# A change to a kernel

A Trainium2 kernel in Tile. Each change is traced through the code before it is run; then its result is given, and at the end why.

## The inputs

From the reference program:

~~~python
D_MODEL = 1024
BATCH = 1
SEQ = 256
DEPTH = 1
CHUNK = 64
M_HEADS = 4
M_HEAD_DIM = D_MODEL // M_HEADS
M_WIDTH = M_HEADS * M_HEAD_DIM
CONV_K = 4
SGU_BLOCK = 128
SGU_GROUPS = 4
SGU_WIDTH = D_MODEL
SGU_GROUP_DIM = SGU_WIDTH // SGU_GROUPS
D_FF = 2816
PROJ_SIZES = (M_WIDTH, M_WIDTH, M_WIDTH, M_WIDTH, M_HEADS, M_HEADS, 2 * SGU_WIDTH, D_MODEL, D_MODEL)
N_PROJ = 4 * M_WIDTH + 2 * M_HEADS + 2 * SGU_WIDTH + 2 * D_MODEL
RMS_EPS = 1e-6
LN_EPS = 1e-5
DEPTH_2 = 2
N_EVEN = (DEPTH_2 + 1) // 2
N_ODD = DEPTH_2 // 2
N_SUB = 3
FFN_RES = 0.5
D_FF_2 = ((8 * D_MODEL // 3 + 127) // 128) * 128
POOL_WINDOWS = (2, 4, 8, 16)
POOL_GROUPS = len(POOL_WINDOWS)
POOL_DIM = D_MODEL // 2
POOL_GROUP_DIM = POOL_DIM // POOL_GROUPS
D_SSM = D_MODEL
SSD_HEADDIM = 64
SSD_HEADS = D_SSM // SSD_HEADDIM
SSD_GROUPS = 2
D_STATE = 128
CONV_DIM = D_SSM + 2 * SSD_GROUPS * D_STATE
SSD_CHUNK = 128
IN_AB = POOL_DIM + D_SSM + CONV_DIM + SSD_HEADS
OUT_AB = POOL_DIM + D_SSM
def setup_inputs(seed=0):
    out = dict(first_inputs(seed))
    for name, value in second_inputs(seed + 1).items():
        if name != "x":
            out[name + "_2"] = value
    return out
def setup_inputs(seed=0):
    import zlib
    import numpy as np
    out = dict(_drawn_inputs(seed))
    spreads = {}
    factors = {'mlstm_conv_b': 8.0,
     'mlstm_b_igate': 8.0,
     'mlstm_head_norm_g': 4.352,
     'sgu_norm_g': 4.095,
     'sgu_norm_b': 8.0,
     'ffn2_norm_g': 3.075,
     'pool_scale_2': 7.122,
     'ssd_conv_b_2': 8.0,
     'ssd_d_2': 8.0,
     'ssd_norm_g_2': 4.354,
     'mla_q_norm_g_2': 8.0,
     'mla_kv_norm_g_2': 8.0}
    for name, (base, spread) in spreads.items():
        noise = np.random.default_rng([zlib.crc32(name.encode()), seed]).standard_normal(out[name].shape)
        drawn = base * np.exp(spread * noise) if base else spread * noise
        out[name] = __import__('jax').numpy.asarray(drawn.astype(out[name].dtype))
    for name, factor in factors.items():
        out[name] = (out[name] * factor).astype(out[name].dtype)
    return out
~~~

## The kernel

This version passes the check below. Parts that the changes do not touch are left out, as marked.

~~~python
from contextlib import ExitStack
import numpy as np
import concourse.bass as bass
import concourse.tile as tile
from concourse import mybir
F32 = mybir.dt.float32
F32R = mybir.dt.float32r
AF = mybir.ActivationFunctionType
ALU = mybir.AluOpType
PSUM = bass.MemoryType.PSUM
P = 128
D = 1024
# ... lines 13 to 28 stand in the diff
    def rows(c):
        return [("rows", wout, idx, k) for k in (2 * c, 2 * c + 1)]
    plan = []
    for c in range(NCH):
        plan += cols(c)
        if 0 < c < NCH - 2:
            plan += rows(c - 1)
    return plan + rows(NCH - 3) + rows(NCH - 2) + rows(NCH - 1)
# ... lines 37 to 41 left out
def _mix_plan():
# ... lines 43 to 53 left out
    return plan + [("rows", "w_mix_out", (0,), k) for k in range(8)]
def _ssd_plan():
    w = "ab_w_in_2"
    plan = _chunk(w, (0,), [(0, 512)])
    for c, tiles in enumerate(((8, 9, 10, 11, 0, 1, 2, 3), (4, 5, 6, 7))):
# ... lines 59 to 61 left out
    return plan + [("rows", "ab_w_out_2", (0,), k) for k in range(12)]
def _mla_plan():
# ... lines 64 to 74 left out
    return plan + [("rows", "mla_w_o_2", (0,), k) for k in range(8)]
STAGES = [
    ("ffn1", _ffn_plan("ffn1_w_in", "ffn1_w_out", (0,))),
# ... lines 78 to 88 left out
def _size(u):
    return D if u[0] == "rows" else u[5] * sum(b - a for a, b in u[3])
def _block(u, arrays):
    w = arrays[u[1]][u[2]]
    if u[0] == "rows":
        return w[u[3] * P:(u[3] + 1) * P]
    k, nk = u[4], u[5]
    rows = w[k * P:(k + nk) * P]
    cols = np.concatenate([rows[:, a:b] for a, b in u[3]], axis=1)
    return cols.reshape(nk, P, -1).transpose(1, 0, 2).reshape(P, -1)
# ... lines 99 to 101 left out
def pack_weights(units, arrays):
    total = sum(_size(u) for u in units) * P
    out = np.empty(total, np.float32)
    off = 0
    for grp in groups(len(units)):
        pair = [units[i] for i in grp]
        n = sum(_size(u) for u in pair)
        view = out[off:off + P * n].reshape(P, n)
# ... lines 110 to 115 left out
def pack_mod(a):
    return np.ascontiguousarray(
        a.reshape(2, D, 9, 8, P).transpose(0, 2, 3, 4, 1)).reshape(144, P, D)
def _pk(v):
    return np.ascontiguousarray(v.reshape(-1, P).T)
def _rep(v):
    return np.ascontiguousarray(np.broadcast_to(v.reshape(1, -1), (P, v.size)))
def _skinny(w):
    return np.ascontiguousarray(w.reshape(8, P, -1).transpose(1, 0, 2)).reshape(P, -1)
VEC = [
    ("g_ffn1", lambda a: _pk(a["ffn1_norm_g"]), 8),
# ... lines 127 to 130 left out
    ("mconv_w", lambda a: np.ascontiguousarray(
        a["mlstm_conv_w"][0].reshape(4, 16, P).transpose(2, 1, 0)).reshape(P, 64), 64),
    ("mconv_b", lambda a: _pk(a["mlstm_conv_b"]), 16),
    ("b_if", lambda a: np.concatenate([_rep(a["mlstm_b_igate"][0]), _rep(a["mlstm_b_fgate"][0])], axis=1), 8),
    ("b_s", lambda a: np.ascontiguousarray(a["sgu_b_s"][0].T), 4),
    ("w_if", lambda a: _skinny(a["w_mix_in"][0][:, MIX_IF:MIX_IF + 8]), 64),
    ("sconv_w", lambda a: np.ascontiguousarray(
        a["ssd_conv_w_2"][0].reshape(4, 12, P).transpose(2, 1, 0)).reshape(P, 48), 48),
# ... lines 139 to 148 left out
VOFF = {}
_o = 0
for _n, _f, _w in VEC:
    VOFF[_n] = (_o, _w)
    _o += _w
NVEC = _o
def pack_vec(a):
    return np.concatenate([f(a) for _, f, _ in VEC], axis=1)
def pack_rows(a):
    return np.stack([a["mlstm_head_norm_g"][0], a["sgu_norm_g"][0], a["sgu_norm_b"][0], a["final_norm_g"],
                     a["final_norm_g_2"], a["c_2"][0]])
def constants():
    ident = np.eye(P, dtype=np.float32)
    tri = np.triu(np.ones((P, P), np.float32))
    neg = np.triu(np.full((P, P), NEG, np.float32), 1)
    inv = (ROPE_THETA ** (-np.arange(0, 32, 2, dtype=np.float64) / 32)).astype(np.float32)
    band = np.zeros((P, 4, 3, P), np.float32)
    s = np.arange(S)[:, None]
    t = np.arange(S)[None, :]
    for g, win in enumerate((2, 4, 8, 16)):
        full = np.where((s <= t) & (s > t - win), 1.0 / np.minimum(t + 1.0, win), 0.0) - (s == t)
# ... lines 170 to 172 left out
    return ident, np.concatenate([tri, neg, _rep(inv)], axis=1), band.reshape(P, -1)
class Builder:
    RAW_BUFS = 3
    MAIN = 6
    LAG = 1
    LAGS = (2, 4, 5, 6)
    SLOTS = ((1, 1, 1, 2, 2),)
    AHEAD = 2
    NB = (7, 0, 6)
    PEND = 2
# ... lines 183 to 188 stand in the diff
    FFN_AT = (3, 2)
    SSD_HELD = 5
    SSD_FAST = 4
    SSD_GRANT = 2
    SSD_AT = {"d3": 4, "dec": 7, "pool": 4, "pool2": 6, "exp": (10, 11), "cb": 6, "mmul": (12, 14), "y1": (12, 19),
              "y2": (15, 20), "y3a": (13, 19), "y3b": (17, 21), "zpost": (18, 23), "ytr": (21, 26), "silu": 1, "xt": 3}
    def __init__(self, ctx, tc, aps, stages):
        self.tc, self.nc, self.ctx, self.aps = tc, tc.nc, ctx, aps
# ... lines 197 to 202 left out
        for gi, grp in enumerate(self.groups):
# ... lines 204 to 209 left out
        self.raws = {}
        self.next_raw = 0
        self.next_split = 0
        self.taken = 0
        self.freed = 0
        self.ready = {}
        self.where = {}
        self.main_free = self.MAIN
# ... lines 218 to 224 left out
        self.clock = 0
# ... lines 226 to 237 left out
        self.pend = None
        self.rstd = [None, None]
    def pool(self, name, bufs, space=None):
# ... lines 241 to 243 left out
    def slot(self, i, shape, dtype, name):
        return self.p_slot.tile(shape, dtype, tag="s%d" % i, name=name)
    def _load_raw(self):
        i = self.next_raw
        o, n = self.offs[i]
        t = self.p_raw.tile([P, 2 * D], F32, tag="raw", name="raw")
        self.nc.sync.dma_start(out=t[:, 0:n], in_=self.aps["wts"][o:o + P * n].rearrange("(p n) -> p n", p=P))
        self.raws[i] = t
        self.next_raw += 1
    def grant(self, slots):
        used = set(self.where.values()) | {w for _, w in self.recycle}
# ... lines 255 to 261 left out
    def _recycle(self, force=False):
        while self.recycle and (force or self.recycle[0][0] <= self.clock):
            w = self.recycle.pop(0)[1]
            if w is None:
                self.main_free += 1
            elif w in self.granted:
                self.extra_free.append(w)
    def _split_one(self):
        u = self.next_split
        gi, base, last = self.group_of[u]
        while self.next_raw <= gi:
            self._load_raw()
        n = _size(self.units[u])
        src = self.raws[gi][:, base:base + n]
        if self.main_free:
            self.main_free -= 1
            self.where[u] = None
            t = self.p_split.tile([P, 2, DP], F32R, tag="sp", name="sp")
        else:
            w = self.extra_free.pop(0)
            self.where[u] = w
            t = self.slot(w, [P, 2, DP], F32R, "sx") if w < 8 else None
        if t is None:
            hi, lo = (self.p_gate.tile([P, D], F32R, tag="gate", name="sg") for _ in range(2))
        else:
            a, b = SHIFT if self.units[u][0] == "cols" and self.units[u][5] == 8 else (0, 0)
            hi, lo = t[:, 0, a:a + D], t[:, 1, b:b + D]
        self.nc.scalar.activation(out=hi[:, 0:n], in_=src, func=AF.Copy)
        self.nc.vector.tensor_tensor(out=lo[:, 0:n], in0=src, in1=hi[:, 0:n], op=ALU.subtract)
        self.ready[u] = (hi, lo)
        self.next_split += 1
        if last:
            del self.raws[gi]
            while self.next_raw < len(self.offs) and len(self.raws) < self.RAW_BUFS:
                self._load_raw()
    def pump(self, most=99):
        while most and self.next_split < len(self.units) and (self.main_free or self.extra_free):
            self._split_one()
            most -= 1
    def take(self):
        u = self.taken
        while self.next_split <= u:
            if not (self.main_free or self.extra_free):
                self._recycle(True)
            self._split_one()
        self.taken += 1
        return self.ready.pop(u)
    def free(self):
        self.recycle.append((self.clock + self.LAG, self.where.pop(self.freed)))
        self.freed += 1
        self.tick()
    def tick(self):
        self.clock += 1
        self._recycle()
        if not self.paused:
            self.pump(1 if self.slow and self.next_split - self.taken >= 5 else 2)
# ... lines 318 to 323 left out
    def after(self, n, f):
        self.todo.append((self.clock + n, self.seq, f))
        self.seq += 1
    def run_due(self, force=False):
        while True:
            due = sorted(x for x in self.todo if force or x[0] <= self.clock)
# ... lines 330 to 333 left out
    def _mod_load(self):
        t = self.p_mraw.tile([P, D], F32, tag="mraw", name="mraw")
        self.nc.sync.dma_start(out=t, in_=self.aps["mod"][self.mod_next_raw])
# ... lines 337 to 341 left out
    def mod_one(self):
# ... lines 343 to 351 left out
        src = self.mod_raw.pop(i)
        acc = self.mod_acc
        nc.vector.scalar_tensor_tensor(out=src, in0=src, scalar=1.0, in1=self.c_act, op0=ALU.mult, op1=ALU.mult,
# ... lines 355 to 360 left out
    def mod_finish(self, seg, acc):
# ... lines 362 to 365 left out
        if part % 3 == 2:
# ... lines 367 to 371 left out
            self.after(4, fin)
# ... lines 373 to 377 left out
    def mod_bcast(self, seg, v):
        nc = self.nc
        g = self.p_gate.tile([P, D], F32, tag="gate", name="gate")
        for h in range(2):
            ps = self.tp()
            for j in range(4):
                k = 4 * h + j
                nc.tensor.transpose(ps[:, j * P:(j + 1) * P], v[:, k:k + 1].to_broadcast([P, P]), self.ident)
            nc.scalar.activation(out=g[:, h * 512:(h + 1) * 512], in_=ps, func=AF.Copy,
                                 scale=(1.0 if seg % 9 == 5 else 0.5))
        self.mod_gate[seg] = g
    def mod_need(self, seg):
        while self.mod_piece < (seg + 1) * 8:
# ... lines 391 to 396 stand in the diff
    def mm(self):
        return self.p_ps.tile([P, 512], F32, tag="mm", name="mm")
    def tp(self):
        return self.p_ps.tile([P, 512], F32, tag="tp", name="tp")
    def scr(self, name="scr"):
        return self.p_xn.tile([P, D], F32, tag="xn", name=name)
    def small(self, n, name="sm"):
        return self.p_small.tile([P, n], F32, tag="sm%d" % n, name=name)
    def rsqrt(self, src, n=1):
        out = self.small(n, "rs")
        self.nc.gpsimd.tensor_tensor(out=out, in0=src, in1=self.mhalf[:, 0:n], op=ALU.pow)
        return out
    def row_bc(self, i, out):
        self.nc.sync.dma_start(out=out, in_=self.aps["rows"][i].partition_broadcast(P))
    def row_gate(self, i):
        t = self.p_gate.tile([P, D], F32, tag="gate", name="row")
        self.row_bc(i, t)
        return t
    def mm3(self, out, ah, al, bh, bl, first, last):
        nc = self.nc
        nc.tensor.matmul(out, ah, bh, start=first, stop=False)
        nc.tensor.matmul(out, ah, bl, start=False, stop=False)
        nc.tensor.matmul(out, al, bh, start=False, stop=last)
    def setup(self):
        nc = self.nc
        self.p_const = self.pool("const", 1)
        self.p_misc = self.pool("misc", 1)
        self.p_raw = self.pool("rawp", self.RAW_BUFS)
        self.p_split = self.pool("split", self.MAIN)
        self.p_slot = self.pool("slot", 1)
        self.p_xT = self.pool("xT", 1)
        self.p_x = self.pool("x", 1)
        self.p_xn = self.pool("xn", 2)
        self.p_mraw = self.pool("mrawp", 3)
        self.p_gate = self.pool("gate", 3)
        self.p_vec = self.pool("mvec", 8)
# ... lines 433 to 464 stand in the diff
        nc = self.nc
        ss = self.small(2, "ss")
        for h in range(2):
            sl = slice(h * 512, (h + 1) * 512)
            nc.scalar.activation(out=junk[:, sl], in_=src[:, sl], func=AF.Square, scale=1.0 / 32.0,
                                 accum_out=ss[:, h:h + 1])
        ms = self.small(1, "ms")
        nc.vector.scalar_tensor_tensor(out=ms, in0=ss[:, 0:1], scalar=RMS_EPS, in1=ss[:, 1:2], op0=ALU.add,
                                       op1=ALU.add)
        return ms, ss
    def scaled(self, out, src, r):
        for h in range(2):
            sl = slice(h * 512, (h + 1) * 512)
            self.nc.vector.tensor_scalar(out=out[:, sl], in0=src[:, sl], scalar1=r, scalar2=None, op0=ALU.mult)
    def norm_a(self, t, nx, halves=(0, 1)):
        nc = self.nc
        x, fg = self.x[t], nx["end"]
        if nx["fold"]:
            return x
        if 0 in halves:
            self.stat = self.scr("xn"), self.small(2, "ss"), self.small(2, "sg")
        xn, ss, sg = self.stat
        for h in halves:
            sl = slice(h * 512, (h + 1) * 512)
            nc.scalar.activation(out=xn[:, sl], in_=x[:, sl], func=AF.Square, scale=1.0 / 32.0,
                                 accum_out=ss[:, h:h + 1])
            if fg is not None:
                nc.vector.tensor_tensor(out=x[:, sl], in0=x[:, sl], in1=fg[:, sl], op=ALU.mult)
                nc.scalar.activation(out=xn[:, sl], in_=x[:, sl], func=AF.Square, scale=1.0 / 32.0,
                                     accum_out=sg[:, h:h + 1])
        if 1 not in halves:
            return None
        ms = self.small(1, "ms")
        nc.vector.scalar_tensor_tensor(out=ms, in0=ss[:, 0:1], scalar=RMS_EPS, in1=ss[:, 1:2], op0=ALU.add,
                                       op1=ALU.add)
        if fg is None:
            self.scaled(xn, x, self.rsqrt(ms))
            return xn
        m2 = self.small(1, "m2")
        nc.vector.tensor_tensor(out=m2, in0=sg[:, 0:1], in1=sg[:, 1:2], op=ALU.add)
        nc.vector.scalar_tensor_tensor(out=m2, in0=ms, scalar=RMS_EPS, in1=m2, op0=ALU.mult, op1=ALU.add)
        r2 = self.rsqrt(m2)
        r = self.rsqrt(ms)
# ... lines 508 to 514 stand in the diff
        banks = []
        for b in range(2):
            ps = self.tp().rearrange("p (k t) -> p k t", k=4)
            for j in range(4):
                k = 4 * b + j
                nc.tensor.transpose(ps[:, j, :], src[:, k * P:(k + 1) * P], self.ident)
# ... lines 521 to 531 stand in the diff
                                            op=ALU.mult)
                nc.scalar.activation(out=vb[1][:, j], in_=banks[1][:, j], func=AF.Copy, scale=g[:, 4 + j:5 + j])
            else:
                nc.vector.tensor_scalar(out=vb[0][:, j], in0=banks[0][:, j], scalar1=g[:, j:j + 1],
                                        scalar2=sh[:, j:j + 1], op0=ALU.mult, op1=ALU.add)
                nc.scalar.activation(out=vb[1][:, j], in_=banks[1][:, j], func=AF.Identity, scale=g[:, 4 + j:5 + j],
                                     bias=sh[:, 4 + j:5 + j])
        for b in range(2):
# ... lines 540 to 547 stand in the diff
            nc.gpsimd.tensor_tensor(out=r, in0=ms, in1=self.mhalf[:, 0:1], op=ALU.pow)
            self.rstd[t] = r
    def new_xT(self):
        self.xh = self.p_xT.tile([P, 8, S], F32R, tag="xh", name="xh")
        self.xl = self.p_xT.tile([P, 8, S], F32R, tag="xl", name="xl")
    def residual(self, t, accs, gate, halves=(0, 1)):
        nc = self.nc
        x = self.x[t]
        for h in halves:
            sl = slice(h * 512, (h + 1) * 512)
            if isinstance(gate, float):
                nc.vector.scalar_tensor_tensor(out=x[:, sl], in0=accs[h], scalar=gate, in1=x[:, sl], op0=ALU.mult,
                                               op1=ALU.add)
            else:
                nc.vector.tensor_tensor(out=accs[h], in0=accs[h], in1=gate[:, sl], op=ALU.mult)
                nc.vector.tensor_tensor(out=x[:, sl], in0=accs[h], in1=x[:, sl], op=ALU.add)
    def mod_start(self):
        self.row_bc(5, self.c_act)
        for i in range(3):
# ... lines 567 to 581 stand in the diff
            hi, lo = units[i]
            ah, al = lhs(k, t)
            for h in range(2):
                sl = slice(h * 512, (h + 1) * 512)
                nc.tensor.matmul(accs[t][h], ah, hi[:, sl], start=(k == 0), stop=False)
                nc.tensor.matmul(accs[t][h], ah, lo[:, sl], start=False, stop=False)
                if k == last:
                    nc.tensor.matmul(accs[t][h], al, hi[:, sl], start=False, stop=True)
            if k != last:
                for h in range(2):
                    sl = slice(h * 512, (h + 1) * 512)
                    nc.tensor.matmul(accs[t][h], al, hi[:, sl], start=False, stop=False)
            if release:
                self.free()
            if hooks and i in hooks:
                hooks[i]()
    def out_unit(self, lhs, accs, k, last):
        u = self.take()
        self.out_pass([u], lhs, accs, 0, [k], last, False)
        self.out_pass([u], lhs, accs, 1, [k], last, True)
    def finish(self, lhs, accs, ks, last, gate, nxt, hooks=None, units=None):
        gate = gate()
        nx = nxt()
        n = len(ks)
        if units is None:
            units = [self.take() for _ in ks]
            self.out_pass(units, lhs, accs, 0, ks, last, False, hooks)
        if nx is not None:
            self.residual(0, accs[0], gate)
        else:
            self.last_tile(0, [(0, 512, accs[0][0], None), (512, D, accs[0][1], None)], gate)
            rest = self.tp()[:, 0:256]
            def project(a, b, acc, first):
                for u, k in zip(units, ks):
                    ah, al = lhs(k, 1)
                    self.mm3(acc, ah, al, u[0][:, a:b], u[1][:, a:b], first and k == ks[0], k == last)
            self.last_tile(1, [(0, 512, accs[1][0], lambda acc: project(0, 512, acc, False)),
                               (512, D, accs[1][1], lambda acc: project(512, 768, acc[:, 0:256], False)),
                               (768, D, rest, lambda acc: project(768, D, acc, True))], gate)
            return
        s0 = self.norm_a(0, nx)
# ... lines 623 to 630 left out
        hook(self.NB[1] if nx["fold"] else self.NB[2] if nx["end"] is not None else self.NB[0],
             lambda: self.norm_b(0, s0, nx))
        hook(h0, lambda: (self.residual(1, accs[1], gate, (0,)), self.norm_a(1, nx, (0,))))
# ... lines 634 to 637 left out
        s1 = self.norm_a(1, nx, (1,))
        self.pend = lambda: self.norm_b(1, s1, nx)
        self.slow = True
    def out_half_pass(self, units, lhs, acc, t, ks, last, early, hooks):
        order = [(i, h) for i in range(early) for h in range(2)]
        order += [(i, h) for h in range(2) for i in range(early, len(ks))]
        for step, (i, h) in enumerate(order):
            hi, lo = units[i]
            ah, al = lhs(ks[i], t)
            sl = slice(h * 512, (h + 1) * 512)
            self.mm3(acc[h], ah, al, hi[:, sl], lo[:, sl], ks[i] == 0, ks[i] == last)
            if h:
                self.free()
            for f in hooks.get(step, ()):
                f()
    def last_tile(self, t, pieces, gate):
        nc = self.nc
        x, xn = self.x[t], self.scr("xn")
        n = len(pieces)
        ss = self.small(n, "sl")
        for i, (a, b, acc, run) in enumerate(pieces):
            if run is not None:
                run(acc)
            sl = slice(a, b)
            nc.vector.tensor_tensor(out=acc, in0=acc, in1=gate[:, sl], op=ALU.mult)
            nc.vector.tensor_tensor(out=x[:, sl], in0=acc, in1=x[:, sl], op=ALU.add)
            if i < n - 1:
                sl = slice(a, min(b, pieces[i + 1][0]))
            nc.scalar.activation(out=xn[:, sl], in_=x[:, sl], func=AF.Square, scale=1.0 / 32.0,
# ... lines 667 to 669 left out
            if i == n - 1:
                ms = self.small(1, "ms")
                nc.vector.scalar_tensor_tensor(out=ms, in0=ss[:, i - 1:i], scalar=RMS_EPS, in1=ss[:, i:i + 1],
                                               op0=ALU.add, op1=ALU.add)
                r = self.rsqrt(ms)
            nc.vector.tensor_tensor(out=x[:, sl], in0=x[:, sl], in1=self.fg[:, sl], op=ALU.mult)
        m = 640
        out = self.aps["out"][t * P:(t + 1) * P]
        nc.vector.tensor_scalar(out=xn[:, 0:m], in0=x[:, 0:m], scalar1=r, scalar2=None, op0=ALU.mult)
        nc.scalar.activation(out=xn[:, m:D], in_=x[:, m:D], func=AF.Copy, scale=r)
        nc.sync.dma_start(out=out[:, 0:m], in_=xn[:, 0:m])
        nc.scalar.dma_start(out=out[:, m:D], in_=xn[:, m:D])
    def in_chunk(self, outs, nk, n, lhs, first=False, then=None):
        nu = nk // 2
        units = [None] * nu
        def part(o, units, t, i, m):
            hi, lo = units[i]
            for j in range(2):
                k = 2 * i + j
                ah, al = lhs(k, t)
                self.mm3(o[t][:, 0:m], ah, al, hi[:, j * m:(j + 1) * m], lo[:, j * m:(j + 1) * m], k == 0,
                         k == nk - 1)
        if first:
            p, self.pend = self.pend, None
            units = [self.take() for _ in range(nu)]
# ... lines 695 to 701 left out
            if then is not None and self.clock:
                for i in range(max(0, min(self.AHEAD, nu - 1, self.next_split - self.taken))):
                    self.ahead.append(self.take())
                    part(then[0], self.ahead, 0, i, then[1])
            for i in range(nu):
                part(outs, units, 1, i, n)
                self.free()
# ... lines 709 to 712 left out
        for i in range(nu):
            if i >= n_ahead:
                units[i] = self.take()
                part(outs, units, 0, i, n)
            part(outs, units, 1, i, n)
            self.free()
    def x_lhs(self, k, t):
        sl = slice(t * P, (t + 1) * P)
# ... lines 721 to 726 stand in the diff
        accs = [[None, None], [None, None]]
        row = [None]
        def hT(c):
            return hbuf[c % 2][:, (c // 2) % 2]
        def post(c, outs):
            for t in range(2):
                sg = buf[:, t]
                h = buf[:, 2 + 2 * (c % 3) + t]
                if fold:
                    nc.scalar.activation(out=sg, in_=outs[t][:, 0:256], func=AF.Silu, scale=self.rstd[t])
                    nc.vector.scalar_tensor_tensor(out=h, in0=outs[t][:, 256:512], scalar=self.rstd[t], in1=sg,
# ... lines 738 to 741 left out
        def trans(c):
            dst = hT(c)
            for t in range(2):
                h = buf[:, 2 + 2 * (c % 3) + t]
                ps = self.tp()[:, 0:256].rearrange("p (k t) -> p k t", k=2)
                for j in range(2):
                    nc.tensor.transpose(ps[:, j, :], h[:, j * P:(j + 1) * P], self.ident)
                hi, lo = (dst[:, i, :, t * P:(t + 1) * P] for i in range(2))
                nc.scalar.activation(out=hi, in_=ps, func=AF.Copy)
# ... lines 751 to 770 stand in the diff
            g, u = (o.rearrange("p (m t) -> p m t", m=2) for o in outs)
            if fold:
                r = row[0].unsqueeze(1).to_broadcast([P, 2, S])
                nc.vector.tensor_tensor(out=sg, in0=g, in1=r, op=ALU.mult)
                nc.scalar.activation(out=sg, in_=sg, func=AF.Silu)
                nc.vector.tensor_tensor(out=h, in0=u, in1=r, op=ALU.mult)
                nc.vector.tensor_tensor(out=h, in0=h, in1=sg, op=ALU.mult)
            else:
                nc.scalar.activation(out=sg, in_=g, func=AF.Silu)
                nc.vector.tensor_tensor(out=h, in0=u, in1=sg, op=ALU.mult)
        def chan_split(c):
            h, dst = buf[:, 2 + 2 * (c % 3):4 + 2 * (c % 3)], hT(c)
            nc.scalar.activation(out=dst[:, 0], in_=h, func=AF.Copy)
            nc.vector.tensor_tensor(out=dst[:, 1], in0=h, in1=dst[:, 0], op=ALU.subtract)
        def lhs(k, t):
            d = hT(k // 2)
            sl = slice(t * P, (t + 1) * P)
# ... lines 788 to 806 stand in the diff
            if c == 1:
                units = [self.take(), self.take()]
                self.out_pass(units, lhs, accs, 0, [0, 1], last, False)
                self.out_pass(units, lhs, accs, 1, [0, 1], last, True)
            elif 0 < c < NCH - 2:
# ... lines 812 to 818 stand in the diff
            if c == NCH - 3:
                self.mod_rate = 0.0
        self.revoke()
        self.finish(lhs, accs, list(range(last - 5, last + 1)), last, gate, nxt, {0: lambda: chan_split(NCH - 1)})
    def conv_a(self, ps, tmp, w, b):
        nc = self.nc
        nc.scalar.activation(out=tmp, in_=ps, func=AF.Identity, scale=w[:, 3:4], bias=b)
# ... lines 826 to 828 left out
    def m_tile(self):
        hi, lo = self.take()
        ps = self.mm()[:, 0:S]
        for k in range(8):
            sl = slice(k * P, (k + 1) * P)
            self.mm3(ps, hi[:, sl], lo[:, sl], self.xh[:, k, :], self.xl[:, k, :], k == 0, k == 7)
        return ps
    def skinny(self, name, n):
        nc = self.nc
        w = self.p_misc.tile([P, 2, 128], F32R, tag="skw", name="skw")[:, :, 0:8 * n]
        nc.scalar.activation(out=w[:, 0], in_=self.v(name), func=AF.Copy)
        nc.vector.tensor_tensor(out=w[:, 1], in0=self.v(name), in1=w[:, 0], op=ALU.subtract)
        buf = self.p_misc.tile([16, S], F32, tag="skT", name="skT")[0:n]
        def project():
            ps = self.tp()[0:n, 0:S]
            for k in range(8):
                sl = slice(k * n, (k + 1) * n)
                self.mm3(ps, w[:, 0, sl], w[:, 1, sl], self.xh[:, k], self.xl[:, k], k == 0, k == 7)
            nc.scalar.activation(out=buf, in_=ps, func=AF.Copy)
        def turn():
            ps = self.tp()
# ... lines 850 to 864 left out
    def misc(self, shape, name):
        return self.p_misc.tile(shape, F32, tag=name, name=name)
    def mix(self, gate, nxt, fold):
# ... lines 868 to 870 left out
        qT = self.slot(0, [P, 8, S], F32, "qT")
        kT = self.slot(1, [P, 8, S], F32, "kT")
        vx = self.slot(2, [P, 2112], F32, "vx")[:, 0:2056].rearrange("p (t h d) -> p t h d", t=2, h=4)
        tok = self.misc([P, 16], "tok")
# ... lines 875 to 879 left out
        def g1():
            ps = if_run()
            nc.vector.tensor_tensor(out=ifs, in0=ps.rearrange("p (t c) -> p t c", t=2),
                                    in1=self.v("b_if").unsqueeze(1).to_broadcast([P, 2, 8]), op=ALU.add)
# ... lines 884 to 886 left out
            nc.scalar.activation(out=y, in_=y, func=AF.Exp, scale=-1.0)
            self.log1p(y, w, p)
            nc.vector.scalar_tensor_tensor(out=f, in0=f, scalar=0.0, in1=p, op0=ALU.min, op1=ALU.subtract)
        def g2():
            gw = st["gw"] = self.slot(4, [4, 6, S], F32, "gw")
            ps = self.tp()
# ... lines 893 to 899 left out
            nc.vector.tensor_tensor(out=gw[:, 3], in0=ps[0:4, 0:S], in1=gw[:, 2], op=ALU.subtract)
# ... lines 901 to 903 left out
        def g3():
            gw = st["gw"]
            ps = self.tp()
# ... lines 907 to 909 left out
            nc.vector.tensor_copy(out=tok, in_=ps[:, 0:16])
        def g4(h):
            E = st["E"]
            ps = self.tp()
            nc.tensor.matmul(ps[:, 0:S], self.ident[0:4, h:h + 1].to_broadcast([4, P]), st["gw"][:, 4], start=True,
# ... lines 915 to 985 left out
        for h in range(4):
# ... lines 987 to 995 left out
            if h == 0:
                rows = st["rows"] = self.slot(7, [P, 2, D], F32, "rows")
# ... lines 998 to 1004 left out
        rows = st["rows"]
# ... lines 1006 to 1023 left out
        def s1(t):
# ... lines 1025 to 1098 left out
    def ssd(self, gate, nxt, fold):
# ... lines 1100 to 1202 left out
        outs = [self.mm(), self.mm()]
# ... lines 1204 to 1227 left out
        T = self.SSD_AT
# ... lines 1229 to 1263 left out
        def ytr(g, t):
# ... lines 1265 to 1273 left out
            hi, lo = (yT[g][:, i, :, t * P:(t + 1) * P] for i in range(2))
# ... lines 1275 to 1280 left out
        for g, tiles in enumerate(((8, 9, 10, 11, 0, 1, 2, 3), (4, 5, 6, 7))):
# ... lines 1282 to 1291 left out
        def lhs(k, t):
            src, j = (yp, k) if k < 4 else (yT[(k - 4) // 4], (k - 4) % 4)
            sl = slice(t * P, (t + 1) * P)
            return src[:, 0, j, sl], src[:, 1, j, sl]
        held = self.SSD_HELD
# ... lines 1297 to 1305 left out
    def rope_tables(self, wait=0):
# ... lines 1307 to 1309 left out
        pos_i = self.pos_i
        pos = self.misc([P, 2], "pos")
# ... lines 1312 to 1322 left out
        for _ in range(5):
# ... lines 1324 to 1335 left out
        self.after(wait, last) if wait else last()
# ... lines 1337 to 1348 left out
    def mla(self, gate, nxt, fold):
        nc = self.nc
        scale = 1.0 / float(np.sqrt(96.0))
# ... lines 1352 to 1360 left out
        def q_split(c, t):
# ... lines 1362 to 1368 left out
            hi, lo = (a[:, 3 * c:3 * c + 3, t * P:(t + 1) * P] for a in qkvT)
            nc.scalar.activation(out=hi, in_=v, func=AF.Copy)
            nc.vector.tensor_tensor(out=lo, in0=v, in1=hi, op=ALU.subtract)
        def kv_split():
# ... lines 1373 to 1380 left out
            hi, lo = (a[:, 6:8] for a in qkvT)
            nc.scalar.activation(out=hi, in_=v, func=AF.Copy)
            nc.vector.tensor_tensor(out=lo, in0=v, in1=hi, op=ALU.subtract)
        def q_rstd():
            for t in range(2):
                ms = self.small(1, "ms")
# ... lines 1387 to 1394 left out
        for c in range(3):
# ... lines 1396 to 1413 left out
            for t in range(2):
# ... lines 1415 to 1419 left out
                else:
                    nc.scalar.activation(out=qa[t][:, 768:1024], in_=outs[t][:, 0:256], func=AF.Copy)
                    nc.scalar.activation(out=tmp[:, t, 0:256], in_=outs[t][:, 0:256], func=AF.Square,
                                         scale=1.0 / 16.0, accum_out=ssk[t])
# ... lines 1424 to 1435 left out
        def ukv(which, half):
            outs = [self.mm(), self.mm()]
            self.in_chunk(outs, 2, 512, sub_lhs(kvT))
            for t in range(2):
                dst = kx[t] if which == 0 else vx[:, t]
                nc.scalar.activation(out=dst[:, 8 * half:8 * half + 8, 0:64],
                                     in_=outs[t].rearrange("p (h d) -> p h d", d=64), func=AF.Copy,
                                     scale=rkv[:, t:t + 1])
        def uq_nope(half):
            outs = [self.mm(), self.mm()]
            self.in_chunk(outs, 6, 512, sub_lhs(qaT))
            for t in range(2):
                nc.scalar.activation(out=qx[t][:, 8 * half:8 * half + 8, 0:64],
                                     in_=outs[t].rearrange("p (h d) -> p h d", d=64), func=AF.Copy,
                                     scale=rq[:, t:t + 1])
# ... lines 1451 to 1516 left out
        def slot(i):
            if 0 <= i - lg < 16 and (i - lg) % 2 == 1:
                st_g((i - lg) // 2)
            if 0 <= i - le < 16:
                st_e(i - le)
            if 0 <= i - ld < 16:
                st_d(i - ld)
            if 0 <= i - lb < 16:
                st_b(i - lb)
            if i < 16:
                st_a(i)
        nslot = [0]
        def slots(n):
            for _ in range(n):
                if nslot[0] < total:
                    slot(nslot[0])
                    nslot[0] += 1
        self.mod_rate = self.mod_left / 16.0
        outs = [self.mm(), self.mm()]
# ... lines 1536 to 1542 left out
        work += [self.scr("att"), self.scr("att")]
        oT.append(self.slot(0, [P, 2, 4, S], F32R, "oT0"))
        for i, n in enumerate(self.SLOTS[0]):
            self.after(1 + i, lambda n=n: slots(n))
# ... lines 1547 to 1549 left out
        oT.append(self.slot(1, [P, 2, 4, S], F32R, "oT1"))
        accs = [[self.mm(), self.mm()], [self.mm(), self.mm()]]
        score_ps += accs[1]
        self.mod_rate = 0.0
        def o_lhs(k, t):
            sl = slice(t * P, (t + 1) * P)
# ... lines 1556 to 1558 left out
        for k in range(8):
            slots(max(0, 2 * k + 2 + lg + (1 if k < 7 else 0) - nslot[0]))
            if k == 0:
                self.pump()
                self.revoke()
            units.append(self.take())
            if k == self.MLA_PRE[0]:
                self.grant((3, 4, 5, 6, 7))
                self.pump(self.MLA_PRE[1])
# ... lines 1568 to 1571 left out
def program(tc, aps, stages):
# ... lines 1573 to 1575 left out
    with tc.manual_schedule(), ctx:
        b = Builder(ctx, tc, aps, stages)
# ... lines 1578 to 1580 left out
        def entry(i):
# ... lines 1582 to 1585 left out
            if name not in seg0:
                return {"g": b.v("g_" + name), "sh": None, "end": None, "fold": name != "mix"}
# ... lines 1588 to 1590 left out
            return {"g": b.mod_vec.pop(seg + 1), "sh": b.mod_vec.pop(seg), "end": end, "fold": False}
# ... lines 1592 to 1597 left out
        if aps.get("mod") is not None:
# ... lines 1599 to 1601 left out
            else:
                b.after(b.MOD_START, b.mod_start)
        b.begin(entry(0))
        for i, name in enumerate(names):
            b.mod_left += MOD_PIECES[name] if aps.get("mod") is not None else -1000
            b.mod_rate = 0.0
            run = {"mix": b.mix, "ssd": b.ssd, "mla": b.mla}.get(name, b.ffn)
            if name == "ffnA1":
# ... lines 1610 to 1621 stand in the diff
        "cst": np.concatenate([ident, pack_vec(a), cst], axis=1),
        "sgu": np.ascontiguousarray(a["sgu_w_s"][0].transpose(2, 0, 1)),
        "pool": np.concatenate([band, np.ascontiguousarray(a["pool_w_2"][0].transpose(1, 0, 2)).reshape(P, -1)],
                               axis=1),
        "pos": np.ascontiguousarray(a["positions_2"].reshape(2, P).T),
    }
def kernel(**inputs):
    import concourse.bacc as bacc
    from concourse.bass_utils import run_bass_kernel_spmd
    a = {k: np.asarray(v) for k, v in inputs.items()}
    packed = host_arrays(a, STAGES)
    nc = bacc.Bacc("TRN2", target_bir_lowering=False, num_devices=1, dynamic_dma_scratch_size=2048)
    arrays, aps = {}, {}
    for name in INS:
        arr = packed[name]
        arrays["in_" + name] = arr
        aps[name] = nc.dram_tensor("in_" + name, arr.shape, mybir.dt.from_np(arr.dtype), kind="ExternalInput").ap()
    aps["out"] = nc.dram_tensor("out_0", (S, D), F32, kind="ExternalOutput").ap()
    with tile.TileContext(nc) as tc:
        program(tc, aps, STAGES)
    r = run_bass_kernel_spmd(nc, [arrays], core_ids=[0])
    return r.results[0]["out_0"].reshape(1, S, D)
~~~

## The check

Each version is built for the chip and then run in the instruction-level simulator with its race detector on. The run must end, and the outputs must be finite and agree with the reference within bounds. A version can fail by a data race, a semaphore race, a deadlock, NaN or inf, wrong values, a read of memory that it has not written, or a refusal by the build. The simulator fills memory that was never written with NaN and refuses most reads of bytes that still belong to an earlier tile. Tile gives a tile its slot at its first write; tiles of one tag take their slots in the order in which the code first writes them, while other ready work may be reordered; a deadlock over slots is found when the kernel is built.

## Change 1, to the kernel above

~~~diff
--- before.py
+++ after.py
@@ -13,16 +13,17 @@
 S = 256
 FF = 2816
 NCH = FF // 256
-TOK_CHUNKS = 2
 RMS_EPS = 1e-6
 LN_EPS = 1e-5
 ROPE_THETA = 10000.0
 NEG = -1.0e30
 DP = D + 64
 SHIFT = (16, 48)
+def tok_chunks(win):
+    return 0 if win == "ffn1_w_in" else 2
 def _ffn_plan(win, wout, idx):
     def cols(c):
-        if c >= TOK_CHUNKS:
+        if c >= tok_chunks(win):
             return [u for o in (0, FF) for m in range(2) for u in _mtile(win, idx, o + c * 256 + m * 128)]
         return [("cols", win, idx, [(c * 256, c * 256 + 256), (FF + c * 256, FF + c * 256 + 256)], k, 2)
                 for k in range(0, 8, 2)]
@@ -183,6 +184,7 @@
     PEND_MLA = 3
     MLA_PRE = (6, 1)
     TAIL = 5
+    WARM = (9, 2, 1, 1)
     MOD_START = 8
     MIX_AT = {"g": (2, 4, 7), "g4": 6, "g5": 10, "silu": 2, "hs": (6, 5), "hn": (11, 8), "s1": (1, 2), "s2": (6, 8),
               "merge": (2, 2)}
@@ -391,6 +393,9 @@
             self.mod_left -= 1
             self.mod_one()
         self.mod_flush()
+    def v_of(self, t, name):
+        o, w = VOFF[name]
+        return t[:, P + o:P + o + w]
     def v(self, name, i=0, n=None):
         o, w = VOFF[name]
         return self.vec[:, o + i:o + i + (w if n is None else n)]
@@ -433,32 +438,42 @@
         self.p_small = self.pool("small", 8)
         self.p_ps = self.pool("ps", 4, PSUM)
         self.x = [self.p_x.tile([P, D], F32, tag="x%d" % t, name="x%d" % t) for t in range(2)]
-        for h in range(2):
-            sl = slice(h * 512, (h + 1) * 512)
-            nc.sync.dma_start(out=self.x[0][:, sl], in_=self.aps["x"][0:P, sl])
+        self.xin = self.slot(7, [P, 8, S], F32, "xin")
         cst = self.p_const.tile([P, NVEC + 3 * P + 16], F32, name="cst")
-        lead = P + 32
-        nc.scalar.dma_start(out=cst[:, 0:lead], in_=self.aps["cst"][:, 0:lead])
-        self._load_raw()
+        g = self.v_of(cst, "g_ffn1")
+        nc.scalar.dma_start(out=g, in_=self.v_of(self.aps["cst"], "g_ffn1"))
+        raw = self.p_raw.tile([P, 2 * D], F32, tag="raw", name="raw")
+        self.raws[0] = raw
+        self.next_raw = 1
+        w0 = self.aps["wts"][0:P * D].rearrange("(p n) -> p n", p=P)
+        xT = self.aps["xT"].rearrange("p (k t) -> p k t", k=8)
+        for i in range(4):
+            sl = slice(i * S, (i + 1) * S)
+            nc.sync.dma_start(out=self.xin[:, 2 * i:2 * i + 2], in_=xT[:, 2 * i:2 * i + 2])
+            nc.scalar.dma_start(out=raw[:, sl], in_=w0[:, sl])
         self.ident = cst[:, 0:P]
         self.vec = cst[:, P:P + NVEC]
         self.tri = cst[:, P + NVEC:2 * P + NVEC]
         self.neg = cst[:, 2 * P + NVEC:3 * P + NVEC]
         self.inv = cst[:, 3 * P + NVEC:3 * P + NVEC + 16]
+        self.ones = self.p_const.tile([P, P], F32, name="ones")
+        nc.vector.memset(self.ones, 1.0)
         self.warm = self.p_const.tile([P, 1], F32, name="warm")
         nc.vector.memset(self.warm, 0.0)
         self.preload(AF.Silu)
+        self.warm_ps = self.mm()
+        self.spin(self.WARM[0])
         self._load_raw()
         self._load_raw()
-        nc.sync.dma_start(out=self.x[1], in_=self.aps["x"][P:2 * P, :])
-        nc.sync.dma_start(out=cst[:, lead:], in_=self.aps["cst"][:, lead:])
+        nc.sync.dma_start(out=self.x[0], in_=self.aps["x"][0:P, :])
+        self.cst = cst
         self.pos_i = self.p_const.tile([P, 2], mybir.dt.int32, name="pos_i")
-        nc.sync.dma_start(out=self.pos_i, in_=self.aps["pos"])
-        self.ones = self.p_const.tile([P, P], F32, name="ones")
-        nc.vector.memset(self.ones, 1.0)
         self.mhalf = self.p_const.tile([P, 8], F32, name="mhalf")
         nc.vector.memset(self.mhalf, -0.5)
         self.c_act = self.p_const.tile([P, D], F32, name="c_act")
+    def spin(self, n):
+        for _ in range(n):
+            self.nc.tensor.matmul(self.warm_ps[:, 0:P], self.ones, self.ones, start=True, stop=True)
     def preload(self, func):
         self.nc.scalar.activation(out=self.warm, in_=self.warm, func=func)
     def sumsq(self, t, junk, src):
@@ -508,7 +523,7 @@
         self.scaled(xn, x, r2)
         self.scaled(x, x, r)
         return xn
-    def norm_b(self, t, src, nx, start=False):
+    def norm_b(self, t, src, nx):
         nc = self.nc
         g, sh = nx["g"], nx["sh"]
         tsl = slice(t * P, (t + 1) * P)
@@ -521,11 +536,7 @@
             banks.append(ps)
         vs = self.scr("v") if nx["fold"] else src
         vb = [vs[:, b * 512:(b + 1) * 512].rearrange("p (k t) -> p k t", k=4) for b in range(2)]
-        if start:
-            for b in range(2):
-                nc.vector.tensor_tensor(out=vb[b], in0=banks[b],
-                                        in1=g[:, 4 * b:4 * b + 4].unsqueeze(2).to_broadcast([P, 4, P]), op=ALU.mult)
-        for j in range(0 if start else 4):
+        for j in range(4):
             if sh is None:
                 if j == 0:
                     nc.vector.tensor_tensor(out=vb[0], in0=banks[0], in1=g[:, 0:4].unsqueeze(2).to_broadcast([P, 4, P]),
@@ -540,8 +551,6 @@
             hi, lo = self.xh[:, 4 * b:4 * b + 4, tsl], self.xl[:, 4 * b:4 * b + 4, tsl]
             nc.scalar.activation(out=hi, in_=vb[b], func=AF.Copy)
             nc.vector.tensor_tensor(out=lo, in0=vb[b], in1=hi, op=ALU.subtract)
-            if start:
-                self.pump(1)
         if nx["fold"]:
             ms, _ = self.sumsq(t, self.scr("sq"), self.x[t])
             r = self.p_misc.tile([P, 1], F32, tag="rstd%d" % t, name="rstd")
@@ -567,15 +576,40 @@
             self.after(2 + 2 * i, self._mod_load)
         self.after(3, lambda: self.nc.scalar.activation(out=self.c_act, in_=self.c_act, func=AF.Silu))
     def begin(self, nx):
+        nc = self.nc
+        g = nx["g"]
         self.new_xT()
-        s0 = self.norm_a(0, nx)
-        if nx["fold"]:
-            self.norm_b(0, s0, nx, True)
-        else:
-            self.norm_b(0, s0, nx)
-            self.pump(2)
-        s1 = self.norm_a(1, nx)
-        self.pend = lambda: self.norm_b(1, s1, nx)
+        self.main_free -= 1
+        self.where[0] = None
+        t = self.p_split.tile([P, 2, DP], F32R, tag="sp", name="sp")
+        hi, lo = (t[:, i, o:o + D] for i, o in enumerate(SHIFT))
+        src = self.raws[0]
+        for i in range(4):
+            sl = slice(i * S, (i + 1) * S)
+            for k in (2 * i, 2 * i + 1):
+                nc.scalar.activation(out=self.xh[:, k], in_=self.xin[:, k], func=AF.Copy, scale=g[:, k:k + 1])
+                nc.vector.scalar_tensor_tensor(out=self.xl[:, k], in0=self.xin[:, k], scalar=g[:, k:k + 1],
+                                               in1=self.xh[:, k], op0=ALU.mult, op1=ALU.subtract)
+            nc.scalar.activation(out=hi[:, sl], in_=src[:, sl], func=AF.Copy)
+            nc.vector.tensor_tensor(out=lo[:, sl], in0=src[:, sl], in1=hi[:, sl], op=ALU.subtract)
+        self.ready[0] = (hi, lo)
+        self.next_split = 1
+        del self.raws[0]
+        self._load_raw()
+        nc.sync.dma_start(out=self.x[1], in_=self.aps["x"][P:2 * P, :])
+        o, w = VOFF["g_ffn1"]
+        for sl in (slice(0, P + o), slice(P + o + w, NVEC + 3 * P + 16)):
+            nc.sync.dma_start(out=self.cst[:, sl], in_=self.aps["cst"][:, sl])
+        nc.sync.dma_start(out=self.pos_i, in_=self.aps["pos"])
+        def stat(t):
+            ms, _ = self.sumsq(t, self.scr("sq"), self.x[t])
+            r = self.p_misc.tile([P, 1], F32, tag="rstd%d" % t, name="rstd")
+            nc.gpsimd.tensor_tensor(out=r, in0=ms, in1=self.mhalf[:, 0:1], op=ALU.pow)
+            self.rstd[t] = r
+        self.pump(2)
+        stat(0)
+        self.pump(1)
+        stat(1)
     def out_pass(self, units, lhs, accs, t, ks, last, release, hooks=None):
         nc = self.nc
         for i, k in enumerate(ks):
@@ -721,6 +755,7 @@
         return self.xh[:, k, sl], self.xl[:, k, sl]
     def ffn(self, gate, nxt, fold):
         nc = self.nc
+        tok = 0 if self.clock == 0 else 2
         buf = self.slot(0, [P, 8, 256], F32, "hbuf")
         hbuf = [self.slot(i, [P, 2, 2, 2, S], F32R, "hT%d" % i) for i in (1, 2)]
         self.grant((3, 4, 5, 6, 7))
@@ -751,20 +786,22 @@
                 nc.vector.tensor_tensor(out=lo, in0=ps, in1=hi, op=ALU.subtract)
         def scale_row():
             row[0] = self.p_misc.tile([P, S], F32, tag="skw", name="rrow")
-            ps = self.tp()
+            ps = self.tp() if tok else self.mm()
+            self.warm_ps = None
             for t in range(2):
                 nc.tensor.transpose(ps[:, t * P:(t + 1) * P], self.rstd[t].to_broadcast([P, P]), self.ident)
             nc.scalar.activation(out=row[0], in_=ps[:, 0:S], func=AF.Copy)
         def chan_chunk(c):
             outs = [self.tp(), self.tp()]
-            for o in outs:
-                for m in range(2):
-                    hi, lo = self.take()
-                    for k in range(8):
-                        sl = slice(k * P, (k + 1) * P)
-                        self.mm3(o[:, m * S:(m + 1) * S], hi[:, sl], lo[:, sl], self.xh[:, k], self.xl[:, k], k == 0,
-                                 k == 7)
-                    self.free()
+            for n in range(4):
+                o = outs[n // 2][:, n % 2 * S:(n % 2 + 1) * S]
+                hi, lo = self.take()
+                for k in range(8):
+                    sl = slice(k * P, (k + 1) * P)
+                    self.mm3(o, hi[:, sl], lo[:, sl], self.xh[:, k], self.xl[:, k], k == 0, k == 7)
+                    if not (tok or c or n) and k in (1, 3, 5):
+                        self.spin(self.WARM[(k + 1) // 2])
+                self.free()
             return outs
         def chan_post(c, outs):
             sg, h = (buf[:, i:i + 2] for i in (0, 2 + 2 * (c % 3)))
@@ -788,19 +825,21 @@
             return d[:, 0, k % 2, sl], d[:, 1, k % 2, sl]
         last = 2 * NCH - 1
         for c in range(NCH):
-            if c == 0:
+            if c == 0 and tok:
                 outs, outs1 = [self.tp(), self.tp()], [self.mm(), self.mm()]
                 self.in_chunk(outs, 8, 512, self.x_lhs, True, (outs1, 512))
-            elif c < TOK_CHUNKS:
+            elif c < tok:
                 outs = outs1
                 self.in_chunk(outs, 8, 512, self.x_lhs)
             else:
                 outs = chan_chunk(c)
-            if c < TOK_CHUNKS:
+            if c == 0 and not tok:
+                self.after(2, lambda outs=outs: (scale_row(), chan_post(0, outs)))
+            elif c < tok:
                 post(c, outs)
             else:
                 chan_post(c, outs)
-            if c == 0 and fold:
+            if c == 0 and fold and tok:
                 self.after(2, scale_row)
             if c == 1:
                 accs = [[self.mm(), self.mm()], [self.mm(), self.mm()]]
@@ -812,7 +851,7 @@
                 for k in (2 * c - 2, 2 * c - 1):
                     self.out_unit(lhs, accs, k, last)
             if c < NCH - 1:
-                self.after(self.FFN_AT[c > 0], lambda c=c: (trans if c < TOK_CHUNKS else chan_split)(c))
+                self.after(self.FFN_AT[c > 0], lambda c=c: (trans if c < tok else chan_split)(c))
             self.slow = c < 1
             if c == (3 if self.clock < 40 else 1):
                 self.mod_rate = self.mod_left / (48.0 - 6.0 * c)
@@ -1610,12 +1649,13 @@
                 b.after(16, lambda: b.rope_tables(3))
             run(lambda i=i: gate(i), lambda i=i: entry(i + 1), name in ("ffn1", "ffn2"))
             b.run_due(True)
-INS = ["x", "wts", "mod", "rows", "cst", "sgu", "pool", "pos"]
+INS = ["x", "xT", "wts", "mod", "rows", "cst", "sgu", "pool", "pos"]
 def host_arrays(a, stages):
     ident, cst, band = constants()
     units = [u for s in stages for u in s[1]]
     return {
         "x": np.ascontiguousarray(a["x"][0]),
+        "xT": np.ascontiguousarray(a["x"][0].T.reshape(8, P, S).transpose(1, 0, 2)).reshape(P, -1),
         "wts": pack_weights(units, a),
         "mod": pack_mod(a["mod_w_2"]),
         "rows": pack_rows(a),
~~~

### Trace

1. Hunks in order.
 - `tok_chunks(win)` makes the plan for `ffn1_w_in` all `_mtile` units; every other ffn keeps 2 token chunks.
 - `WARM = (9, 2, 1, 1)` is added, and `v_of` slices `cst` by name.
 - `setup` adds `xin` in tag s7 and loads `g_ffn1` and raw group 0 by hand. `ones` moves up, and `warm_ps` takes one `mm` bank. The `x[1]`, `cst` and `pos` loads move to `begin`.
 - `norm_b` loses its `start` form.
 - `begin` builds `xh`/`xl` from `xin`, splits unit 0 inline and computes both `rstd`.
 - `ffn` gains `tok`. `scale_row` and `chan_post(0)` are deferred together, and `chan_chunk` is flattened with spins inside.
 - `INS` and `host_arrays` gain `xT`.

2. Plan against consumer. For ffn1, `cols(c)` yields four units: o=0 with m=0,1, then o=FF with m=0,1. `chan_chunk` walks n=0..3 with `outs[n // 2][:, n % 2 * S:(n % 2 + 1) * S]`, so n=0,1 fill the gate bank halves and n=2,3 the up bank halves. Rows follow from c=1 as `rows(0)`, and `c == 1` takes two units with k=0,1. At c=2, `out_unit` takes k=2,3 from `rows(1)`. At c=8 the last in-loop rows are `rows(7)`, k=14,15; `finish` then takes 16..21, six units for chunks 8 to 10. Order and count agree.

3. Does `tok` agree with the plan on every call? `tok = 0 if self.clock == 0 else 2`. Only `tick` advances the printed clock; `begin` calls `pump` and never `free`, so the first ffn sees 0. A later ffn sees a positive clock and its plan has 2 token chunks, provided that it does not name `ffn1_w_in`; most of STAGES is left out.

4. Unit 0. Old and new units both have 1024 columns: 512·2 before, 128·8 now. `w0 = wts[0:P * D]` is right if group 0 holds one unit. `groups` is left out, so this rests on unseen code; no printed line contradicts it. Bookkeeping in `begin`: `main_free` goes 6 to 5, `where[0] = None`, `ready[0]` and `next_split = 1` are set, `raws[0]` is deleted. `free` later pops `where[0]`, as for any main unit. The tile is [128, 2, 1088]; `SHIFT` gives hi 16..1040 and lo 48..1072, both inside 1088. Each trip copies 256 columns and trips 0 to 3 cover 1024, so every column that `chan_chunk` reads is written.

5. Raw buffers. `RAW_BUFS` is 3: raw 0 by hand, `_load_raw` for 1 and 2, then raw 3 after `del self.raws[0]`. Raw 3 reuses raw 0's slot and is traced after all four splits. Could the sync queue stall on that wait for ever? The splits need the `xin` DMAs, issued earlier on sync, and raw pieces and `g` from the scalar queue, issued before any ACT compute. None needs a later sync DMA. `x[1]` and the rest of `cst` follow raw 3, and their first readers (`stat(1)`, the ident transposes) are traced later still. There is no cycle.

6. `xin` contents. Host: `x.T.reshape(8, P, S).transpose(1, 0, 2)` gives [p, k, t], flattened to [128, 2048]. Device: `rearrange("p (k t) -> p k t", k=8)`, loaded two k at a time, so i=3 loads k=6,7. `xh[:, k]` is Copy with scale g[:, k]; `xl` is (xin·g) − xh. That is the fold form, x·g with rstd applied later, and `entry(0)` gives fold true with `sh` None for ffn1. Operands are SBUF with [P,1] pointer scalars, legal for ACT and DVE.

7. Does s7 collide with a split tile? `grant((3, 4, 5, 6, 7))` lets a later `sx` tile of 8704 bytes take s7, which `xin` held at 8192. `xin` is first written in setup and last read in `begin`, before the grant in `ffn`. Tile orders the new tile's first write after `xin`'s accessors. The tag already holds 8704 bytes, so space does not grow.

8. `cst` in pieces. Does any read come before its bytes? `v_of` writes P+o..P+o+8, with o=0 since `g_ffn1` is first in VEC. `begin` fills 0..P and P+8..end, so the three DMAs are disjoint and cover the tile. Between them only `g` is read. `rstd` uses `mhalf`, set by a memset in setup. `ident` is first read by `scale_row`, after its load is traced.

9. Spins. `ones` is memset before `spin(9)`. Each spin writes 128 fp32 columns of `warm_ps` with start and stop set. In chunk 0, n=0, spins of 2, 1, 1 come at k=1,3,5, inside an open accumulation group on `outs[0]`. Can start=True clear that group's bits? The Trainium skill's PSUM page says that `first_mm` clears the whole 2 KiB bank holding its output, and only that bank. `warm_ps` is an `mm` tile and `outs[0]` a `tp` tile, so the banks differ. Nobody reads `warm_ps`, and only TensorE writes it, whose matmuls complete in program order. The group survives.

10. Half-bank groups in `outs`. n=1 starts at k=0 in the bank that holds n=0's finished result. The clear touches bits, not data, and n=0 adds nothing more, so the sums stand.

11. PSUM slots. The `mm` order in ffn1 is warm, row, then four accs over 4 slots. The third and fourth accs need warm's and row's slots. Warm's last spin is in chunk 0; row is read by ACT into `row[0]` before out_pass is traced. `tp` order: two for chunk 0, two for chunk 1, then chunk 2 reuses chunk 0's pair. That pair must be read before chunk 2 begins.

12. Deferred work by clock. Chunk 0's four frees end at 4. `after(2, ...)` puts `scale_row` and `chan_post(0)` at 6; `FFN_AT[0]` = 3 puts `chan_split(0)` at 7. Chunk 1 runs ticks 5 to 8, so both fire inside it if `tick` drains due work; lines 318 to 323 are left out, but other hooks depend on this too. `chan_post(1)` at 8 finds `row[0]` set. `out_pass` for k=0,1 then reads hT(0), written at 7. `chan_split(1)` is set at clock 10, due at 12, inside chunk 2 and before rows k=2,3. Step 11's requirement is also met, since `chan_post(0)` comes before chunk 2. The lambda binds `outs=outs`, so the rebinding at c=1 does no harm.

13. `scale_row` with `tok` 0 sets `warm_ps = None` at clock 6; no spin runs later, since `not (tok or c or n)` holds only for chunk 0, n=0. In ffn1 `in_chunk` is never called, so `pend` is not consumed; the new `begin` no longer sets it, and `finish` sets it for the next stage. No `norm_b` call printed still passes `start`.

14. Residual data. `x[0]` comes in one DMA and `x[1]` in `begin`; `sumsq` reads both, with `scr`, two buffers of tag xn, as its junk output, before `residual` modifies x. `rstd` has shape [P,1], as `norm_b` made it.

15. Weighing. No fault follows from the printed lines. The riskiest new access is the spin inside an open accumulation group, closed by `self.warm_ps = self.mm()` being its own bank. Next is s7 reuse, closed by `xin`'s last read in `begin`. Unit 0's hand-made load rests on the omitted `groups`. The forecast is a pass.

Verdict before the run: it passes the check (chance of passing: 83 in 100).

### Result

The version passed the check. It also gave the right result on a Trainium2 chip.

## Why change 1 passed

A near version deadlocked:

~~~text
DeadlockException: Deadlock detected!
Tile mm_468 (needed by I-483, InstMatmult from kernel.py::620) is waiting for a slot of tag 'mm' (without tag= or offset=, a tile's tag is its name) of pool 'ps' (bufs=4); all of that tag's slots are held by mm_115, mm_465, mm_466, mm_467.
Tile sp_487 (needed by I-488, InstActivation from kernel.py::291) is waiting for a slot of tag 'sp' (without tag= or offset=, a tile's tag is its name) of pool 'split' (bufs=6); all of that tag's slots are held by sp_295, sp_327, sp_361, sp_388, sp_426, sp_455.
[cut]
~~~

From that version to this one:

~~~diff
--- before.py
+++ after.py
@@ -787,5 +787,6 @@
         def scale_row():
             row[0] = self.p_misc.tile([P, S], F32, tag="skw", name="rrow")
-            ps = self.tp()
+            ps = self.tp() if tok else self.mm()
+            self.warm_ps = None
             for t in range(2):
                 nc.tensor.transpose(ps[:, t * P:(t + 1) * P], self.rstd[t].to_broadcast([P, P]), self.ident)
@@ -799,5 +800,5 @@
                     sl = slice(k * P, (k + 1) * P)
                     self.mm3(o, hi[:, sl], lo[:, sl], self.xh[:, k], self.xl[:, k], k == 0, k == 7)
-                    if c == n == tok and k in (1, 3, 5):
+                    if not (tok or c or n) and k in (1, 3, 5):
                         self.spin(self.WARM[(k + 1) // 2])
                 self.free()
~~~

The easiest place to break is the `mm` tag. `spin` writes `warm_ps`, an `mm` tile, and `c == 1` needs four more for `accs`, with `bufs=4`. All four accumulate until `finish`, so the last write to `warm_ps` must come before the fourth of them is first written.

`if not (tok or c or n) and k in (1, 3, 5)` spins only in chunk 0 of the first ffn, so the last write to `warm_ps` comes before `accs`. `self.warm_ps = None` then drops the name.

The near version had `c == n == tok`. With `tok` 0 that gives the same spins, but with `tok` 2 it is also true at c=2, n=2 of each later ffn. Those spins write the same tile, and Tile's release of a tile depends on all its accessors. The message fits: `mm_115`, which is `warm_ps` (the only `mm` tile that the printed code of that version makes before `accs`), and `mm_465` to `mm_467` fill the tag while `mm_468`, likely the fourth of `accs`, waits. The six `sp` tiles are likely held behind that stalled matmul.

The other edit drops the reference and takes the row from `mm`; no run separates the two edits. The deciding rule, release after the last accessor, comes from Tile; the slot count comes from code and message.

The trace in hindsight. The forecast was right. Step 11 decided it: warm, row and four accs share four `mm` slots, and "Warm's last spin is in chunk 0" lets the accs in; step 13 confirms that no spin follows. Recounted: rows 14 and 15 at c=8 and 16 to 21 in `finish`, clocks 6, 7 and 12, and 8192 against 8704 bytes in s7. Steps 3, 4, 6 and 12 rested partly on left-out lines: STAGES, `groups`, `seg0` and the draining of `todo`. The pass, in the simulator and on the chip, settles those doubts for this version.

To carry over. When a long-lived PSUM scratch tile shares a tag with accumulators that need every slot, evaluate the condition guarding its writes for every later call: one later write keeps its slot held.
